# Recurrent and sparse latent-attention layer with output projection and final norm

A Trainium2 kernel in raw Bass, and a series of changes to it. Each change is traced through the code, then its result is given.

The kernel runs one program per engine inside a single `nc.Block`, and counted semaphores order all traffic between them. Each float32 operand of the input projections is split into a high float32r part by the Scalar engine and a low remainder by the Vector or GpSimd engine, and `triple` sums three matmuls per product into the `PJ` banks of PSUM. For the token index, tiles `T_QI` to `T_LRU - 1` each give two heads and 12 units: `score` writes a unit into `X[m % 2]`, `relus` writes its ReLU to `relu[m % 2]`, and `add_scores` adds it, weighted, into a slice of `scores`. These units are interleaved with the projection of the next tile. A gated recurrence over `G` groups, attention over `NH` heads and the output projection with its norm follow.

## The inputs

The reference program's inputs, by name, type and shape:

~~~text
x: float32 [1, 1024, 2048]
norm_g: float32 [1, 2048]
w_in: float32 [1, 2048, 5456]
conv_w: float32 [1, 4, 1024]
conv_b: float32 [1, 1024]
lru_wa: float32 [1, 8, 128, 128]
lru_ba: float32 [1, 1024]
lru_wx: float32 [1, 8, 128, 128]
lru_bx: float32 [1, 1024]
lru_lambda: float32 [1, 1024]
ckv_norm_g: float32 [1, 256]
idx_k_norm_g: float32 [1, 64]
idx_k_norm_b: float32 [1, 64]
w_uk: float32 [1, 8, 128, 256]
w_uv: float32 [1, 8, 256, 128]
w_out: float32 [1, 2048, 2048]
rel_bias: float32 [32, 8]
final_norm_g: float32 [2048]
~~~

## The kernel

This version passes the check below. Parts that the changes do not touch are left out, as marked.

~~~python
import math
from contextlib import ExitStack
import concourse.bass as bass
from concourse import mybir
F32 = mybir.dt.float32
F32R = mybir.dt.float32r
BF16 = mybir.dt.bfloat16
ALU = mybir.AluOpType
ACT = mybir.ActivationFunctionType
AX = mybir.AxisListType
ds = bass.ds
P = 128
D = 2048
S = 1024
KT = D // P
QB = S // P
LRU = 1024
G = LRU // P
CONV = 4
NH = 8
HD = 128
C = 256
CT = C // P
IH = 16
ID = 64
TOPK = 256
BUCKETS = 32
MAX_DIST = 128
EPS = 1e-6
NT = 512
COL_XA, COL_GA, COL_Q, COL_CKV, COL_GB, COL_QI, COL_KI = 0, 1024, 2048, 3072, 3328, 4352, 5376
KW = ID + IH
PIECES = 4
PK = KT // PIECES
T_KW, T_C, T_QI, T_LRU, T_ATT = 0, 1, 3, 11, 27
TILES = 43
PARS = (CONV + 4) * G + CT + 2
XB = 4
AHEAD = 3
FIRST_SCORED = TOPK // P
UNITS = 2 * (QB - FIRST_SCORED)
FULL = sum((q + 1) * P for q in range(QB))
OFF = [P * q * (q + 1) // 2 for q in range(QB)]
SCORED = FULL - OFF[FIRST_SCORED]
NEG = -3.0e38
TAKEN = -3.38e38
BIG = 1.0e30
ROUNDS = TOPK // 8
BR = 3 * P
OC = 512
OCH = D // OC
OPK = 2
OP = KT // OPK
HALF_T = 4
CHUNKS = 2 * OCH
def off(q):
    return OFF[q] - OFF[FIRST_SCORED]
class Tally:
    def __init__(self, sem):
        self.sem, self.base, self.n = sem, 0, 0
    def did(self, ins):
        ins.then_inc(self.sem, 1)
        self.n += 1
        return self.base + self.n
    def now(self):
        return self.base + self.n
    def enter(self, i, per):
        self.start, self.per = self.base + self.n, per
        self.base, self.n = self.start + i * per, 0
    def leave(self, count):
        assert self.n == self.per, (self.n, self.per)
        self.base, self.n = self.start + count * self.per, 0
def layer(nc, a, out):
    x, w_in, w_out = a["x"][0], a["w_in"][0], a["w_out"][0]
    yl_d = nc.dram_tensor("y_lru_dram", [G, P, S], F32).ap()
    q_d = nc.dram_tensor("q_dram", [NH, P, S], F32).ap()
    gate_d = nc.dram_tensor("gate_dram", [NH, P, S], F32).ap()
    c_d = nc.dram_tensor("c_dram", [CT, P, S], F32).ap()
    wk_d = nc.dram_tensor("wuk_dram", [NH, P, CT, HD], F32).ap()
    bias_h = nc.dram_tensor("bias_rows", [NH, P * BR], F32)
    bias_d = bias_h.ap()
    ctx = ExitStack()
    with ctx:
        def sem(name):
            return ctx.enter_context(nc.semaphore(name))
        def alloc(stack):
            return lambda name, shape, dt=F32: stack.enter_context(nc.sbuf_tensor(name, shape, dt))
# ... lines 88 to 92 left out
        par_t = sb("par_t", [P, PARS])
        conv_w = par_t[:, 0:CONV * G].rearrange("p (j g) -> p j g", g=G)
        lru_p = par_t[:, CONV * G:(CONV + 4) * G].rearrange("p (k g) -> p k g", g=G)
        c_g = par_t[:, PARS - 4:PARS - 2]
        k_gb = par_t[0:ID, PARS - 2:PARS]
        decay = sb("decay", [P, 2, G])
        sp_t = sb("sp_t", [P, 5, G])
        eps = sb("eps", [P, 1])
        pause = sb("pause", [P, 1])
        stat = sb("stat", [P, 3 * XB])
        w_nat = sb("w_nat", [P, QB, IH])
        sums = sb("sums", [P, QB, 3])
        ph = ExitStack()
        sbp = alloc(ph)
        w_raw = sbp("w_raw", [P, PIECES, PK, P])
        w_hi = sbp("w_hi", [P, PIECES, PK, P], F32R)
        w_lo = sbp("w_lo", [P, PIECES, PK, P], F32R)
        p0 = ExitStack()
        s0 = alloc(p0)
        xin = s0("xin", [P, XB, D])
        g_bc = s0("g_bc", [P, D])
        junk = s0("junk", [P, D], BF16)
        par_rows = s0("par_rows", [PARS, P])
        onehot = s0("onehot", [BUCKETS, BR])
        rel = s0("rel", [BUCKETS, NH])
# ... lines 118 to 212 left out
        PS = [ctx.enter_context(nc.psum_tensor(f"ps{i}", [P, S], F32)) for i in range(4)]
        PJ, X = PS[0:2], PS[2:4]
        PROB_AT = [15 * P, 16 * P, 18 * P, 8 * P, 0, 15 * P, 8 * P, 0]
        prob = [prob_sb[:, PROB_AT[q]:PROB_AT[q] + (q + 1) * P] for q in range(QB)]
        LG = [PS[0][:, 0:NT], PS[0][:, NT:S], PS[1][:, 0:NT], PS[1][:, NT:S], PS[2], PS[0], PS[1], PS[2]]
        LAST = [3, 4, 4, 5, 5, 4, 3, 3]
# ... lines 219 to 315 left out
        o_mm = sem("o_mm")
        o_add = sem("o_add")
        o_sq = sem("o_sq")
        f_tot = sem("f_tot")
        f_sd = sem("f_sd")
        f_out = sem("f_out")
        out_st = [sem(f"out_st{q}") for q in range(HALF_T)]
        act_step = sem("act_step")
        dve_step = sem("dve_step")
        pool_step = sem("pool_step")
        def x_bank(i, j):
            return (PS[2 * (i % 2) + j] if i < XB else X[j])[:, :]
        def out_piece(n):
            j = n // 2
            if n % 2 == 0:
                return wo_hi[:, j % 2, :, :], wo_lo[:, j % 2, :, :]
            return hT_hi[:, OPK * j:OPK * (j + 1), 0:OC], hT_lo[:, OPK * j:OPK * (j + 1), 0:OC]
        def w_rows(c0, n):
            v = w_in.rearrange("(j k p) e -> j p k e", j=PIECES, p=P)
            return [v[j, :, :, ds(c0, n)] for j in range(PIECES)]
        block = ctx.enter_context(nc.Block())
        @block.sync
        def _(sp):
            def weights(t, c0, n=P):
                for j, src in enumerate(w_rows(c0, n)):
                    sp.wait_ge(w_lo_s, 4 * t + j + 1)
                    sp.dma_start(w_raw[:, j, :, 0:n], src).then_inc(w_in_s[j], 16)
            def x_load(i):
                sp.dma_start(xin[:, i, :], x[i * P:(i + 1) * P, :]).then_inc(x_in[i], 16)
# ... lines 345 to 353 left out
            for name, n, m in [("conv_w", CONV * G, P), ("conv_b", G, P), ("lru_ba", G, P), ("lru_bx", G, P),
# ... lines 355 to 357 left out
                src = v.rearrange("j (g p) -> (j g) p", p=P) if len(v.shape) == 2 else v.rearrange("(g p) -> g p", p=m)
                sp.dma_start(par_rows[rows:rows + n, 0:m], src).then_inc(small_in, 16)
                rows += n
            weights(T_KW, COL_KI, KW)
            for i in range(QB - XB):
                sp.wait_ge(x_tp, 2 * i + 2)
                sp.dma_start(xin[:, i, :], x[(i + XB) * P:(i + XB + 1) * P, :]).then_inc(x_rest[i], 16)
            sp.wait_ge(bias_cp, 1)
            sp.dma_start(bias_d.rearrange("h (p m) -> h p m", p=P),
# ... lines 367 to 377 left out
            def lru_loads(g):
                weights(T_LRU + 2 * g, COL_XA + g * P)
                weights(T_LRU + 1 + 2 * g, COL_GA + g * P)
            def gate_loads(g):
                sp.wait_ge(gates_mm, g + 1)
                sp.dma_start(w_gates[:, 0, :], a["lru_wa"][0, ds(g, 1)].rearrange("o i j -> (o i) j")
                             ).then_inc(gw_in, 16)
                sp.dma_start(w_gates[:, 1, :], a["lru_wx"][0, ds(g, 1)].rearrange("o i j -> (o i) j")
                             ).then_inc(gw_in, 16)
            lru_loads(0)
            sp.wait_ge(ix_acc, 8 + 8 * UNITS)
            gate_loads(0)
            with sp.Fori(1, G) as g:
# ... lines 391 to 394 left out
            def att_loads(h):
                weights(T_ATT + 2 * h, COL_Q + h * P)
                weights(T_ATT + 1 + 2 * h, COL_GB + h * P)
            def att_stores(h):
                sp.wait_ge(pj_free[1], h + T_ATT // 2 + 2)
                sp.dma_start(q_d[ds(h, 1)].rearrange("o p s -> (o p) s"), av[:, :]).then_inc(q_st, 16)
                sp.wait_ge(pj_free[0], h + (T_ATT + 1) // 2 + 2)
                sp.dma_start(gate_d[ds(h, 1)].rearrange("o p s -> (o p) s"), rg[:, :]).then_inc(gate_st, 16)
            att_loads(0)
# ... lines 404 to 415 left out
            def kv_loads(h, p, early=False):
                sp.wait_ge(wk_lo_s, h + 1)
                sp.dma_start(wk[:, :, :], wk_d[ds(h, 1)].rearrange("o p t d -> (o p) t d")).then_inc(kv_ld[p], 16)
                if not early:
                    sp.wait_ge(kv_mm_s, 4 * h - 4)
                sp.dma_start(wv[p][:, :, :], a["w_uv"][0, ds(h, 1)].rearrange("o (t p) d -> (o p) t d", p=P)
                             ).then_inc(kv_ld[p], 16)
            def qb_loads(h, p):
                sp.dma_start(qT[p][:, :], q_d[ds(h, 1)].rearrange("o p s -> (o p) s")).then_inc(qb_ld[p], 16)
                src = bias_d[ds(h, 1), P - 1:P - 1 + P * (BR - 1)].rearrange("o (p m) -> (o p) m", p=P)[:, 0:2 * P]
                sp.dma_start(tb[p][:, :], src).then_inc(qb_ld[p], 16)
            def tail_loads(h):
                for k in range(2):
                    sp.wait_ge(yl_lo, 2 * h + k + 1)
                    sp.dma_start(yl_raw[:, :], yl_d[ds(h, 1), :, k * NT:(k + 1) * NT].rearrange(
                        "o p s -> (o p) s")).then_inc(yl_ld, 16)
            def head_loads(h, p):
                kv_loads(h, p)
                sp.wait_ge(lg_used, 8 * h - 8)
                qb_loads(h, p)
                tail_loads(h - 1)
# ... lines 437 to 455 left out
            def out_weights(cg, chunk, js=range(OP)):
                for j in js:
                    sp.wait_ge(wo_lo_s, 8 * cg + j + 1)
                    sp.dma_start(wo_raw[:, j % 4, :, :], v_out[j, :, :, ds(chunk * OC, OC)]
                                 ).then_inc(wo_in[j % 4], 16)
# ... lines 461 to 468 left out
            def token_rows(th, q):
                return slice((th * HALF_T + q) * P, (th * HALF_T + q + 1) * P)
            def residual(th, q):
                sp.dma_start(res[q], x[token_rows(th, q), :]).then_inc(res_in, 16)
            def stores(th):
                for q in range(HALF_T):
                    for k in range(2):
                        sp.wait_ge(f_out, 2 * (HALF_T * th + q) + k + 1)
                        half = slice(k * D // 2, (k + 1) * D // 2)
                        sp.dma_start(out[0, token_rows(th, q), half], res[q][:, half]).then_inc(out_st[q], 16)
# ... lines 479 to 501 left out
        def _(pool):
# ... lines 503 to 512 left out
            def low(t, n=P):
                for j in range(PIECES):
                    pool.wait_ge(w_hi_s, 4 * t + j + 1)
                    nc.gpsimd.tensor_tensor(w_lo[:, j, :, 0:n], w_raw[:, j, :, 0:n],
                                            w_hi[:, j, :, 0:n].bitcast(F32), ALU.subtract).then_inc(w_lo_s, 1)
# ... lines 518 to 522 left out
            def low_wk(h, p):
                pool.wait_ge(wk_hi_s, h + 1)
                nc.gpsimd.tensor_tensor(wk_lo[:, :, :], wk[:, :, :], wk_hi[:, :, :].bitcast(F32), ALU.subtract
                                        ).then_inc(wk_lo_s, 1)
# ... lines 527 to 530 left out
            def gate_loads(h):
                for r in range(4):
                    pool.wait_ge(o_used, 4 * h + r + 3)
                    pool.dma_start(gate[:, r % 2, :], gate_d[ds(h, 1), :, 2 * r * P:2 * (r + 1) * P].rearrange(
                        "o p s -> (o p) s")).then_inc(gate_ld[r % 2], 16)
# ... lines 536 to 547 left out
            for n in range(2 * OP):
                pool.wait_ge(wo_hi_s, OP * (CHUNKS - 2) + n + 1)
                hi, lo = out_piece(n)
                nc.gpsimd.tensor_tensor(lo, wo_raw[:, n % 4, :, :], hi.bitcast(F32), ALU.subtract).then_inc(wo_lo_s, 1)
        @block.scalar
        def _(act):
# ... lines 554 to 564 left out
            def square(i):
                act.wait_ge(x_in[i] if i < XB else x_rest[i - XB], 16)
                step.did(nc.scalar.activation(junk[:, :], xin[:, i % XB, :], ACT.Square,
                                              accum_out=stat[:, i % XB:i % XB + 1]))
            def root_x(i):
                act.wait_ge(act_step, i + 2)
                nc.scalar.activation(stat[:, XB + i % XB:XB + i % XB + 1], stat[:, i % XB:i % XB + 1], ACT.Sqrt,
                                     scale=1.0 / D, bias=eps[:, :]).then_inc(x_sd, 1)
            def high_x(i):
                for j in range(2):
                    act.wait_ge(x_tp, 2 * i + j + 1)
                    nc.scalar.activation(
                        hT_hi[:, 8 * j:8 * j + 8, i * P:(i + 1) * P],
                        x_bank(i, j).rearrange("p (t s) -> p t s", s=P), ACT.Copy).then_inc(h_hi, 1)
            def high(t, js=range(PIECES), n=P):
                for j in js:
                    act.wait_ge(w_in_s[j], 16 * t + 16)
                    act.wait_ge(w_used, 4 * t + j + 1)
                    nc.scalar.activation(w_hi[:, j, :, 0:n], w_raw[:, j, :, 0:n], ACT.Copy).then_inc(w_hi_s, 1)
            act.wait_ge(eps_made, 1)
            s = step.did(nc.scalar.activation(junk[:, 0:1], eps[:, :], ACT.Sqrt))
# ... lines 586 to 589 left out
            act.wait_ge(bias_mm, 1)
            nc.scalar.activation(bias_sb[:, :], X[0][0:NH, 0:BR], ACT.Copy).then_inc(bias_cp, 1)
            for i in range(QB):
                if i + 1 < QB:
# ... lines 594 to 600 left out
            act.wait_ge(small_tp, 1)
            nc.scalar.activation(par_t[:, :], X[1][:, 0:PARS], ACT.Copy).then_inc(small_cp, 1)
            act.wait_ge(bias_st, 16)
            act.wait_ge(w_used, done(0))
            nc.scalar.activation(kw_sb[:, :], PJ[0][0:KW, :], ACT.Copy).then_inc(pj_free[0], 1)
            high(2)
            act.wait_ge(w_used, done(1))
            nc.scalar.activation(c_sb[:, 0, :], PJ[1][:, :], ACT.Copy).then_inc(pj_free[1], 1)
            act.wait_ge(pj_free[1], 2)
            nc.scalar.activation(c_sq[:, 0, :], c_sb[:, 0, :], ACT.Square).then_inc(c_sq_s, 1)
            act.wait_ge(k_dev, 1)
            nc.scalar.activation(k_t[:, :], kw_sb[0:ID, :], ACT.Square).then_inc(k_sq, 1)
            high(3)
            act.wait_ge(w_used, done(2))
            nc.scalar.activation(c_sb[:, 1, :], PJ[0][:, :], ACT.Copy).then_inc(pj_free[0], 1)
            act.wait_ge(pj_free[0], 3)
            nc.scalar.activation(c_sq[:, 1, :], c_sb[:, 1, :], ACT.Square).then_inc(c_sq_s, 1)
            act.wait_ge(k_var, 1)
            nc.scalar.activation(k_t[:, :], X[1][0:ID, :], ACT.Sqrt, bias=eps[0:ID, :]).then_inc(k_sd, 1)
            act.wait_ge(k_nrm, 1)
            nc.scalar.activation(k_t[:, :], kw_sb[0:ID, :], ACT.Identity, scale=k_gb[:, 0:1],
                                 bias=k_gb[:, 1:2]).then_inc(k_ln, 1)
            act.wait_ge(k_ln, 1)
            nc.scalar.activation(ki_hi[0:ID, :], k_t[:, :], ACT.Copy).then_inc(k_ln, 1)
            nc.scalar.activation(ki_hi[ID:P, :], k_t[:, :], ACT.Copy).then_inc(k_ln, 1)
            high(4)
            act.wait_ge(sp_in, 1)
            nc.scalar.activation(sp_t[:, 1, :], sp_t[:, 0, :], ACT.Exp).then_inc(sp_exp, 1)
            act.wait_ge(c_var, 1)
            nc.scalar.activation(c_rs[:, :], X[1][:, :], ACT.Sqrt, bias=eps[:, :]).then_inc(c_sd, 1)
            act.wait_ge(ki_done, 2)
            act.wait_ge(w_tp, 1)
            def stacks(t, par):
                act.wait_ge(w_used, done(t))
                act.wait_ge(ix_mm, t * UNITS - UNITS * (T_QI - 1))
                nc.scalar.activation(stack_a[par][0:ID, :], PJ[par][0:ID, :], ACT.Copy).then_inc(st_hi, 1)
                nc.scalar.activation(stack_b[par][ID:P, :], PJ[par][ID:P, :], ACT.Copy).then_inc(st_hi, 1)
            def relus(t, ms):
                for m in ms:
                    q = FIRST_SCORED + m % (UNITS // 2)
                    w = (q + 1) * P
                    k = t * UNITS + (m - UNITS * T_QI)
                    act.wait_ge(ix_mm, k + 1 + 2 * UNITS)
                    act.wait_ge(ix_acc, k + 7)
                    nc.scalar.activation(relu[m % 2][:, 0:w], X[m % 2][:, 0:w], ACT.Relu).then_inc(ix_relu, 1)
            def act_b(t, par):
                stacks(t - 1, 1 - par)
                for j in range(PIECES):
                    high(t + 1, [j])
                    relus(t - 1, range(min(4 * j, UNITS), min(4 * j + 4, UNITS)))
            act_b(T_QI + 1, 0)
            act.wait_ge(c_st, 16 * CT)
# ... lines 653 to 655 left out
            act_b(T_LRU, 1)
            act.wait_ge(ix_acc, 8 + 8 * UNITS)
            act.wait_ge(dec_s, 1)
            def lru(g, first=False):
                par = lambda k: lru_p[:, k, ds(g, 1)]
                if not first:
                    high(g * 2 + (T_LRU + 1))
                act.wait_ge(w_used, g * 8 + done(T_LRU))
                act.wait_ge(y_lru, g + 1)
                nc.scalar.activation(xc[:, :], PJ[1][:, :], ACT.Identity, scale=conv_w[:, CONV - 1, ds(g, 1)],
                                     bias=par(0)).then_inc(xc0, 1)
                act.wait_ge(gw_in, g * 32 + 32)
                nc.scalar.activation(wg_hi[:, :, :], w_gates[:, :, :], ACT.Copy).then_inc(wg_hi_s, 1)
                act.wait_ge(pj_free[1], g + T_LRU // 2 + 2)
                nc.scalar.activation(xc_hi[:, :], xc[:, :], ACT.Copy).then_inc(xc_hi_s, 1)
                high(g * 2 + (T_LRU + 2))
                act.wait_ge(gates_mm, g + 2)
                nc.scalar.activation(rg[:, :], X[0][:, :], ACT.Sigmoid, bias=par(1)).then_inc(r_sig, 1)
                nc.scalar.activation(ig[:, :], X[1][:, :], ACT.Sigmoid, bias=par(2)).then_inc(i_sig, 1)
                act.wait_ge(y_st, 16 * g + 16)
                nc.scalar.activation(sg[:, :], PJ[0][:, :], ACT.Sigmoid).then_inc(g_sig, 1)
                act.wait_ge(r_sig, g + 1)
                nc.scalar.activation(th[:, :], rg[:, :], ACT.Tanh, scale=decay[:, 0, ds(g, 1)])
                s = step.did(nc.scalar.activation(av[:, :], rg[:, :], ACT.Exp, scale=decay[:, 1, ds(g, 1)]))
                act.wait_ge(act_step, s)
                nc.scalar.activation(rg[:, :], av[:, :], ACT.Square).then_inc(a_sq, 1)
                act.wait_ge(one_m, g + 1)
                nc.scalar.activation(th[:, :], th[:, :], ACT.Sqrt).then_inc(root, 1)
# ... lines 684 to 688 left out
            act.wait_ge(y_lru, G + 1)
            def high_wk(p, turn):
                act.wait_ge(kv_ld[p], turn * 32 + 32)
                nc.scalar.activation(wk_hi[:, :, :], wk[:, :, :], ACT.Copy).then_inc(wk_hi_s, 1)
            def att(h, last):
                high(h * 2 + (T_ATT + 1))
                act.wait_ge(w_used, h * 8 + done(T_ATT))
                act.wait_ge(q_st, h * 16 + 16)
                nc.scalar.activation(av[:, :], PJ[1][:, :], ACT.Copy, scale=-HD ** -0.5).then_inc(pj_free[1], 1)
                if not last:
                    high(h * 2 + (T_ATT + 2))
                else:
                    act.wait_ge(c_ld, 16)
                    act.wait_ge(w_used, 4 * (TILES - 1) + G // PK + 4)
                    nc.scalar.activation(c_hi, c_t[:, :, :], ACT.Copy).then_inc(c_hi_s, 1)
                    high_wk(0, 0)
                act.wait_ge(w_used, h * 8 + done(T_ATT + 1))
                act.wait_ge(pj_free[0], h + (T_ATT + 1) // 2 + 1)
                nc.scalar.activation(ig[:, :], PJ[0][:, :], ACT.Sigmoid).then_inc(d_sig, 1)
            att(0, False)
            for k in range(2):
# ... lines 710 to 717 left out
            def kv(h, p, part, ks=range(2)):
                for k in ks:
# ... lines 720 to 723 left out
                    else:
                        dst, src = vN[p][:, 4 * k:4 * k + 4, :], src.rearrange("p (t d) -> p t d", d=HD)
                    nc.scalar.activation(dst, src, ACT.Copy).then_inc(kv_cp, 1)
            def softexp(h, q):
                act.wait_ge(lg_used, 8 * h + q + 1)
                nc.scalar.activation(prob[q], prob[q], ACT.Exp, scale=-1.0,
                                     bias=sums[:, q, 0:1], accum_out=sums[:, q, 1:2]).then_inc(p_exp, 1)
            def p_copy(h, q):
                act.wait_ge(p_tp, 8 * h + q + 4)
                if q % 2 == 0:
                    act.wait_ge(ro_mm, 4 * h + q // 2 + 3)
                nc.scalar.activation(pT[(q // 2) % 2][:, 0:q + 1, (q % 2) * P:(q % 2) * P + P],
                                     LG[q][:, 0:(q + 1) * P].rearrange("p (t s) -> p t s", s=P),
                                     ACT.Copy).then_inc(p_cp, 1)
# ... lines 738 to 772 left out
            def out_high(cg, js):
                for j in js:
                    act.wait_ge(wo_in[j % 4], 32 * cg + 16 * (j // 4) + 16)
                    act.wait_ge(wo_used, 8 * cg + j + 1)
                    nc.scalar.activation(wo_hi[:, j % 2, :, :], wo_raw[:, j % 4, :, :], ACT.Copy
                                         ).then_inc(wo_hi_s, 1)
            def squares(cg, c, half=None):
                for q in range(HALF_T):
                    act.wait_ge(o_add, 4 * cg + q + 9)
# ... lines 782 to 788 left out
            def root_mean(q, n):
                act.wait_ge(f_tot, 1 if n > 1 else q + 2)
                nc.scalar.activation(fstat[:, 1, q:q + n], fstat[:, 0, q:q + n], ACT.Sqrt, scale=1.0 / D,
                                     bias=eps[:, :]).then_inc(f_sd, 1)
            out_high(0, range(2))
            def last_high(ns):
                for n in ns:
                    act.wait_ge(wo_in[n % 4], 32 * (CHUNKS - 2) + 16 * (n // 4) + 16)
                    if n % 2 == 0:
                        act.wait_ge(wo_used, OP * (CHUNKS - 2) + n // 2 + 1)
                    nc.scalar.activation(out_piece(n)[0], wo_raw[:, n % 4, :, :], ACT.Copy).then_inc(wo_hi_s, 1)
            with act.Fori(0, OCH - 1) as c:
                out_high(c, range(2, OP))
# ... lines 802 to 816 left out
        @block.tensor
        def _(pe):
            nc.tensor.sem_inc(w_used, PIECES)
            nc.tensor.sem_inc(wo_used, 2)
            nc.tensor.sem_inc(ix_mm, 2 * UNITS)
            nc.tensor.sem_inc(gates_mm, 1)
            nc.tensor.sem_inc(p_tp, 3)
            nc.tensor.sem_inc(ro_mm, 4)
            pe.wait_ge(bias_in, 32)
            nc.tensor.matmul(X[0][0:NH, 0:BR], rel[:, :], onehot[:, :], start=True, stop=True).then_inc(bias_mm, 1)
            pe.wait_ge(id_made, 1)
            pe.wait_ge(bias_cp, 1)
            def triple(o, j, k, n, m):
                kt = j * PK + k
                hi, lo = hT_hi[:, kt, n * NT:(n + 1) * NT], hT_lo[:, kt, n * NT:(n + 1) * NT]
                whi, wlo = w_hi[:, j, k, 0:m], w_lo[:, j, k, 0:m]
                nc.tensor.matmul(o, wlo, hi, start=(kt == 0), stop=False)
                nc.tensor.matmul(o, whi, lo, start=False, stop=False)
                return nc.tensor.matmul(o, whi, hi, start=False, stop=(kt == KT - 1))
            def turn_x(i):
                pe.wait_ge(x_norm, i + 1)
                for j in range(2):
                    pe.wait_ge(h_lo, 2 * i + j + (1 if i < XB else 3))
                    for n in range(8):
                        last = nc.tensor.transpose(x_bank(i, j)[:, n * P:(n + 1) * P],
                                                   xin[:, i % XB, (8 * j + n) * P:(8 * j + n + 1) * P], ident[:, :])
                    last.then_inc(x_tp, 1)
            for i in range(QB):
                turn_x(i)
                if i >= XB:
                    pe.wait_ge(h_lo, 4 + 2 * XB)
                    pe.wait_ge(w_lo_s, i - XB + 1 + PIECES)
                    for k in range(PK):
                        triple(PJ[0][0:KW, 0:NT], i - XB, k, 0, KW)
            pe.wait_ge(h_lo, 4 + 2 * QB)
            def project_tile(t, par, turn, m=P, between=None, ns=range(2)):
                pe.wait_ge(pj_free[par], turn + 1)
                for j in range(PIECES):
                    pe.wait_ge(w_lo_s, 4 * t + j + 1 + PIECES)
                    for k in range(PK):
                        kt = j * PK + k
                        for n in ns:
                            last = triple(PJ[par][0:m, n * NT:(n + 1) * NT], j, k, n, m)
                        if k == PK - 1:
                            last.then_inc(w_used, 1)
                        if between:
                            between(kt)
            project_tile(0, 0, 0, m=KW, ns=[1])
            pe.wait_ge(small_in, 16 * 8)
            nc.tensor.transpose(X[1][:, 0:PARS], par_rows[:, :], ident[0:PARS, 0:PARS]).then_inc(small_tp, 1)
            project_tile(1, 1, 0)
            pe.wait_ge(small_cp, 1)
            pe.wait_ge(pj_free[0], 2)
            pe.wait_ge(ones_made, 1)
            for n in range(2):
                last = nc.tensor.matmul(X[0][0:ID, n * NT:(n + 1) * NT], ones_k[:, :],
                                        kw_sb[0:ID, n * NT:(n + 1) * NT], start=True, stop=True)
            last.then_inc(k_mean, 1)
            project_tile(2, 0, 1)
            pe.wait_ge(k_sq, 1)
            for n in range(2):
                last = nc.tensor.matmul(X[1][0:ID, n * NT:(n + 1) * NT], ones_k[:, :],
                                        k_t[:, n * NT:(n + 1) * NT], start=True, stop=True)
            last.then_inc(k_var, 1)
            for q in range(QB):
                last = nc.tensor.transpose(X[0][:, q * IH:(q + 1) * IH], kw_sb[ID:KW, q * P:(q + 1) * P],
                                           ident[ID:KW, ID:KW])
            last.then_inc(w_tp, 1)
            project_tile(3, 1, 1)
            pe.wait_ge(c_sq_s, 2)
            pe.wait_ge(k_sd, 1)
            for n in range(2):
                for t in range(CT):
                    last = nc.tensor.matmul(X[1][:, n * NT:(n + 1) * NT], ones_c[:, :],
                                            c_sq[:, t, n * NT:(n + 1) * NT], start=(t == 0), stop=(t == CT - 1))
            last.then_inc(c_var, 1)
            def score(t, par, turn, ms, first=False):
                for m in ms:
                    q = FIRST_SCORED + m % (UNITS // 2)
                    w = (q + 1) * P
                    k = t * UNITS + (m - UNITS * T_QI)
                    if m == 0:
                        pe.wait_ge(pj_free[par], turn + 2)
                    if m == 0 and first:
                        pe.wait_ge(ki_done, 2)
                        pe.wait_ge(c_sd, 1)
                        pe.wait_ge(w_nat_s, 1)
                    pe.wait_ge(ix_relu, k + 1)
                    st = (stack_a, stack_b)[m // (UNITS // 2)][par]
                    for n in range(0, w, NT):
                        e = min(n + NT, w)
                        nc.tensor.matmul(X[m % 2][:, n:e], st[:, q * P:(q + 1) * P], ki_lo[:, n:e],
                                         start=True, stop=False)
                        last = nc.tensor.matmul(X[m % 2][:, n:e], st[:, q * P:(q + 1) * P], ki_hi[:, n:e],
                                                start=False, stop=True)
                    last.then_inc(ix_mm, 1)
            def step_b(t, par, turn, first=False):
                before = turn - 1 + par
                project_tile(t, par, turn, between=lambda kt: score(
                    t - 1, 1 - par, before, range(kt - 3, kt - 2) if 3 <= kt < UNITS + 3 else [], first))
            step_b(T_QI + 1, 0, 2, first=True)
            with pe.Fori(0, 3) as i:
                step_b(i * 2 + (T_QI + 2), 1, i + 2)
                step_b(i * 2 + (T_QI + 3), 0, i + 3)
            step_b(T_LRU, 1, T_LRU // 2)
            def lru(g, first=False):
                if not first:
                    project_tile(g * 2 + T_LRU, 1, g + T_LRU // 2)
                project_tile(g * 2 + (T_LRU + 1), 0, g + (T_LRU + 1) // 2)
                pe.wait_ge(gates_lo_s, g + 1)
                pe.wait_ge(i_sig, g + 1)
                for k in range(2):
                    for n in range(2):
                        o, tok = X[k][:, n * NT:(n + 1) * NT], slice(n * NT, (n + 1) * NT)
                        nc.tensor.matmul(o, wg_lo[:, k, :], xc_hi[:, tok], start=True, stop=False)
                        nc.tensor.matmul(o, wg_hi[:, k, :], xc_lo[:, tok], start=False, stop=False)
                        last = nc.tensor.matmul(o, wg_hi[:, k, :], xc_hi[:, tok], start=False, stop=True)
                last.then_inc(gates_mm, 1)
# ... lines 935 to 949 left out
            def keys(o, k):
                for t in range(CT):
                    hi, lo = (hT[:, G - CT + t, k * NT:(k + 1) * NT] for hT in (hT_hi, hT_lo))
                    nc.tensor.matmul(o, wk_lo[:, t, :], hi, start=(t == 0), stop=False)
                    nc.tensor.matmul(o, wk_hi[:, t, :], lo, start=False, stop=False)
                    last = nc.tensor.matmul(o, wk_hi[:, t, :], hi, start=False, stop=(t == CT - 1))
                return last
            def kv_mm(h, p, part, turn):
                if part == 0:
                    pe.wait_ge(wk_lo_s, h + 2)
                else:
                    pe.wait_ge(kv_ld[p], turn * 32 + 32)
                for k in range(2):
                    if part == 0:
# ... lines 964 to 975 left out
                    last.then_inc(kv_mm_s, 1)
            def logits(h, q, p, turn):
                w = (q + 1) * P
                if q == 0:
                    pe.wait_ge(qb_ld[p], turn * 32 + 32)
                    pe.wait_ge(kv_cp, 4 * h + 2)
                pe.wait_ge(p_cp, 8 * h + q + 5 - LAST[q])
# ... lines 983 to 987 left out
            def turn_p(h, q):
                pe.wait_ge(p_norm, 8 * h + q + 1)
                for t in range(q + 1):
                    last = nc.tensor.transpose(LG[q][:, t * P:(t + 1) * P], prob[q][:, t * P:(t + 1) * P],
                                               ident[:, :])
                last.then_inc(p_tp, 1)
# ... lines 994 to 1044 left out
            def banks(u, q):
                return PS[2 * u + q // 2][:, (q % 2) * NT:(q % 2) * NT + OC]
# ... lines 1047 to 1071 left out
            for q in range(HALF_T):
                pe.wait_ge(o_add, 4 * (CHUNKS - 1) + q + 1)
                for kt in range(KT):
                    if q == 0 and kt % OPK == 0:
                        pe.wait_ge(wo_lo_s, OP * (CHUNKS - 2) + 2 * (kt // OPK) + 6)
                    tok = slice((HALF_T + q) * P, (HALF_T + q + 1) * P)
                    whi, wlo = hT_hi[:, kt, 0:OC], hT_lo[:, kt, 0:OC]
# ... lines 1079 to 1084 left out
        def _(dve):
# ... lines 1086 to 1094 left out
            def chain(ins):
                dve.wait_ge(dve_step, step.did(ins))
            def hold():
                nc.vector.memset(pause[:, :], 0.0)
# ... lines 1099 to 1101 left out
            def norm_x(i):
                dve.wait_ge(x_sd, i + 1)
                root, inverse = (stat[:, k * XB + i % XB:k * XB + i % XB + 1] for k in (1, 2))
                chain(nc.vector.reciprocal(inverse, root))
                stt(xin[:, i % XB, :], xin[:, i % XB, :], inverse, g_bc[:, :], ALU.mult, ALU.mult
                    ).then_inc(x_norm, 1)
            def low_x(i):
                for j in range(2):
                    dve.wait_ge(h_hi, 2 * i + j + 1)
                    part = (slice(None), slice(8 * j, 8 * j + 8), slice(i * P, (i + 1) * P))
                    tt(hT_lo[part], x_bank(i, j).rearrange("p (t s) -> p t s", s=P),
                       hT_hi[part].bitcast(F32), ALU.subtract).then_inc(h_lo, 1)
            norm_x(0)
            for i in range(QB):
# ... lines 1116 to 1130 left out
            chain(nc.vector.tensor_scalar(sp_t[:, 2, :], sp_t[:, 4, :], 0.0, None, ALU.max))
            tt(sp_t[:, 0, :], sp_t[:, 4, :], lam, ALU.min).then_inc(sp_in, 1)
            dve.wait_ge(k_mean, 1)
            tt(kw_sb[0:ID, :], kw_sb[0:ID, :], X[0][0:ID, :], ALU.subtract).then_inc(k_dev, 1)
            dve.wait_ge(k_sd, 1)
            chain(nc.vector.reciprocal(k_t[:, :], k_t[:, :]))
            tt(kw_sb[0:ID, :], kw_sb[0:ID, :], k_t[:, :], ALU.mult).then_inc(k_nrm, 1)
            dve.wait_ge(w_tp, 1)
            nc.vector.tensor_scalar(w_nat[:, :, :], X[0][:, 0:QB * IH].rearrange("p (q h) -> p q h", h=IH),
                                    IH ** -0.5 * ID ** -0.5, None, ALU.mult).then_inc(w_nat_s, 1)
            dve.wait_ge(k_ln, 3)
            tt(ki_lo[0:ID, :], k_t[:, :], ki_hi[0:ID, :].bitcast(F32), ALU.subtract).then_inc(ki_done, 1)
            tt(ki_lo[ID:P, :], k_t[:, :], ki_hi[0:ID, :].bitcast(F32), ALU.subtract).then_inc(ki_done, 1)
            dve.wait_ge(sp_exp, 1)
            z, s_, q_, p_ = (sp_t[:, k, :] for k in (1, 3, 4, 0))
            chain(nc.vector.tensor_scalar(s_, z, 2.0, None, ALU.add))
            chain(nc.vector.reciprocal(s_, s_))
            chain(tt(s_, s_, z, ALU.mult))
            chain(tt(q_, s_, s_, ALU.mult))
            chain(nc.vector.tensor_scalar(p_, q_, 1.0 / 13, None, ALU.mult))
            for n in (11, 9, 7, 5, 3):
                chain(stt(p_, p_, 1.0 / n, q_, ALU.add, ALU.mult))
            chain(stt(p_, p_, 1.0, s_, ALU.add, ALU.mult))
            chain(stt(p_, p_, 2.0, sp_t[:, 2, :], ALU.mult, ALU.add))
            chain(nc.vector.tensor_scalar(decay[:, 0, :], p_, 8.0, None, ALU.mult))
            nc.vector.tensor_scalar(decay[:, 1, :], p_, -8.0, None, ALU.mult).then_inc(dec_s, 1)
            def stacks(t, par):
                dve.wait_ge(st_hi, t * 2 - 2 * (T_QI - 1))
                tt(stack_a[par][ID:P, :], PJ[par][0:ID, :], stack_a[par][0:ID, :].bitcast(F32), ALU.subtract)
                tt(stack_b[par][0:ID, :], PJ[par][ID:P, :], stack_b[par][ID:P, :].bitcast(F32), ALU.subtract
                   ).then_inc(pj_free[par], 1)
            def norm_latent(j):
                tok = slice(j * S // 4, (j + 1) * S // 4)
                if j == 0:
                    dve.wait_ge(c_sd, 1)
                chain(nc.vector.reciprocal(c_rs[:, tok], c_rs[:, tok]))
                for t in range(CT):
                    stt(c_sb[:, t, tok], c_sb[:, t, tok], c_g[:, t:t + 1], c_rs[:, tok], ALU.mult, ALU.mult
                        ).then_inc(c_done, 1)
            def add_scores(t, first=False):
                for m in range(UNITS):
                    if first and m % 2 == 1 and m < 8:
                        norm_latent(m // 2)
                    q = FIRST_SCORED + m % (UNITS // 2)
                    w = (q + 1) * P
                    k = t * UNITS + (m - UNITS * T_QI)
                    dve.wait_ge(ix_relu, k + 3)
                    dve.wait_ge(ix_acc, k + 3)
                    acc = scores[:, off(q):off(q) + w]
                    head = t * 2 + (m // (UNITS // 2) - 2 * T_QI)
                    stt(acc, relu[m % 2][:, 0:w], w_nat[:, q, ds(head, 1)], acc, ALU.mult, ALU.add
                        ).then_inc(ix_acc, 1)
            def dve_b(t, par, first=False):
                stacks(t - 1, 1 - par)
                add_scores(t - 1, first)
            dve_b(T_QI + 1, 0, first=True)
            with dve.Fori(0, 3) as i:
                dve_b(i * 2 + (T_QI + 2), 1)
                dve_b(i * 2 + (T_QI + 3), 0)
            stacks(T_QI + 7, 0)
            add_scores(T_QI + 7)
            dve.wait_ge(ix_acc, 8 + 8 * UNITS)
            def top_rounds(n):
                for _ in range(n):
# ... lines 1195 to 1204 left out
            with dve.Fori(0, G) as g:
# ... lines 1206 to 1208 left out
                for n in (1, 2, 3):
# ... lines 1210 to 1213 left out
                    else:
                        tap.then_inc(pj_free[1], 1)
                dve.wait_ge(wg_hi_s, g + 1)
                tt(wg_lo[:, :, :], w_gates[:, :, :], wg_hi[:, :, :].bitcast(F32), ALU.subtract)
                dve.wait_ge(xc_hi_s, g + 1)
                tt(xc_lo[:, :], xc[:, :], xc_hi[:, :].bitcast(F32), ALU.subtract).then_inc(gates_lo_s, 1)
                top_rounds(per)
                dve.wait_ge(a_sq, g + 1)
# ... lines 1222 to 1224 left out
                dve.wait_ge(g_sig, g + 1)
                tt(sg[:, :], PJ[0][:, :], sg[:, :], ALU.mult).then_inc(pj_free[0], 1)
                dve.wait_ge(root, g + 1)
                chain(nc.vector.memset(th[:, 0:1], 1.0))
                chain(tt(ig[:, :], ig[:, :], th[:, :], ALU.mult))
                chain(nc.vector.tensor_tensor_scan(rg[:, :], av[:, :], ig[:, :], 0.0, ALU.mult, ALU.add))
                tt(sg[:, :], sg[:, :], rg[:, :], ALU.mult).then_inc(y_lru, 1)
                step.leave(G)
            dve.wait_ge(y_lru, G + 1)
            def finish_gate(h):
                dve.wait_ge(d_sig, h + 1)
                dve.wait_ge(gate_st, h * 16 + 16)
                tt(rg[:, :], PJ[0][:, :], ig[:, :], ALU.mult).then_inc(pj_free[0], 1)
            with dve.Fori(0, NH - 1) as h:
                step.enter(h, 12 * per)
# ... lines 1240 to 1251 left out
            finish_gate(NH - 1)
            def softmin(h, q, p, turn):
                w = (q + 1) * P
                n = min(w, 2 * P)
                if q == 0:
                    dve.wait_ge(qb_ld[p], turn * 32 + 32)
                dve.wait_ge(lg_mm, 8 * h + q + 1)
                lg = LG[q]
# ... lines 1260 to 1265 left out
            def normalise(h, q):
                dve.wait_ge(p_exp, 8 * h + q + 1)
                chain(nc.vector.reciprocal(sums[:, q, 2:3], sums[:, q, 1:2]))
                nc.vector.tensor_scalar(prob[q], prob[q], sums[:, q, 2:3], None, ALU.mult).then_inc(p_norm, 1)
            def gated(h, r):
                dve.wait_ge(ro_mm, 4 * h + r + 5)
                dve.wait_ge(gate_ld[r % 2], h * 32 + 16 * (r // 2) + 16)
                dve.wait_ge(y_att, 4 * h + r + 1)
                tt(yf[:, :], X[1][:, (r % 2) * NT:(r % 2) * NT + 2 * P], gate[:, r % 2, :], ALU.mult).then_inc(o_used, 1)
            def cut_y(h, r):
                tok = slice(2 * r * P, 2 * (r + 1) * P)
                dve.wait_ge(o_used, 4 * h + r + 5)
                y3 = yf[:, :].rearrange("p (o s) -> p o s", o=1)
                chain(nc.vector.tensor_copy(hT_hi[:, ds(h + G, 1), tok], y3))
                tt(hT_lo[:, ds(h + G, 1), tok], y3, hT_hi[:, ds(h + G, 1), tok].bitcast(F32), ALU.subtract
                   ).then_inc(y_att, 1)
            def low_y(h, k):
                dve.wait_ge(yl_hi, 2 * h + k + 1)
                piece = (slice(None), ds(h, 1), slice(k * NT, (k + 1) * NT))
                tt(hT_lo[piece], yl_raw[:, :].rearrange("p (o s) -> p o s", o=1),
                   hT_hi[piece].bitcast(F32), ALU.subtract).then_inc(yl_lo, 1)
# ... lines 1287 to 1362 left out
_INS = ["x", "norm_g", "w_in", "conv_w", "conv_b", "lru_wa", "lru_ba", "lru_wx", "lru_bx", "lru_lambda",
        "ckv_norm_g", "idx_k_norm_g", "idx_k_norm_b", "w_uk", "w_uv", "w_out", "rel_bias", "final_norm_g"]
def kernel(**inputs):
# ... lines 1366 to 1372 left out
    for name, v in values.items():
        arrays[f"in_{name}"] = v
        aps[name] = nc.dram_tensor(f"in_{name}", v.shape, mybir.dt.from_np(v.dtype), kind="ExternalInput").ap()
    out = nc.dram_tensor("out_0", (1, S, D), F32, kind="ExternalOutput").ap()
# ... lines 1377 to 1380 left out
~~~

## The check

Each version is built for the chip and then run in the instruction-level simulator with its race detector on. The run must end, and the outputs must be finite and agree with the reference within bounds. A version can fail by a data race (a PSUM bank conflict among them), a semaphore race, a deadlock, NaN or inf, wrong values, a read of memory that it has not written, or a refusal by the build. The simulator fills memory that was never written with NaN and refuses most reads of bytes that still belong to an earlier tile.

## Change 1, to the kernel above

~~~diff
--- before.py
+++ after.py
@@ -1171,7 +1171,7 @@
                 for m in range(UNITS):
                     if first and m % 2 == 1 and m < 8:
                         norm_latent(m // 2)
-                    q = FIRST_SCORED + m % (UNITS // 2)
+                    q = FIRST_SCORED + m // 2
                     w = (q + 1) * P
                     k = t * UNITS + (m - UNITS * T_QI)
                     dve.wait_ge(ix_relu, k + 3)
~~~

The change makes add_scores take its query block q from m // 2 instead of m % (UNITS // 2), leaving relus, score and head as they were. Two things are to be checked: whether relu[m % 2][:, 0:w] holds the block and head that add_scores assigns to the same m, and whether the ix_acc wait at k + 3 covers the previous write to the same slice of scores.

`relus` and `score` take block 2 + m % 6, since `UNITS` is 12, while `add_scores` now takes block 2 + m // 2. Unit 1 fills `relu[1]` with block 3 and is added into block 2. Unit 10 fills `relu[0]` with block 6, 896 columns, and is read 1024 wide, although no even unit ever fills more than 896. The head, taken from `m // (UNITS // 2)` in `score` and `add_scores` alike, still matches what the buffer holds, but for units 1 to 10 the block does not.

Eight calls of `add_scores` add 96 to `ix_acc`, and the closing wait is `8 + 8 * UNITS`, so the count starts at 8 and k + 3 covers units up to k - 6. Each unit's relu waits for k + 7, which extends this to unit k - 2. Units 2j and 2j + 1 now share a slice, so unit k - 1 is not covered.

In the first tile `norm_latent`, with its `chain` wait, separates units 0 and 1 up to 6 and 7. Nothing separates 8 and 9: unit 9 reads block 6 of `scores` with unit 8's write unordered. The Trainium skill's VectorE page says the drain between operations does not make this safe. The race precedes unit 10's unwritten read, and the wrong sums would show only in the final comparison.

Verdict: it fails with a data race.

Result: the version failed with a data race.

~~~text
RaceCondition: Single-core race (core 0)
READ(scores) without proper synchronization with prior op WRITE(scores) which is DVE instruction #89, but this READ is only synchronized with DVE instructions through #88.
Prior Instruction I-6755 : DVE TensorScalarPtr wait:S[ix_acc]>=11 out=[dt.float32@scores_set+2304:[[4224, 128], [1, 896]]] in=[dt.float32@relu0_set:[[1024, 128], [1, 896]], dt.float32@w_nat_set+97:[[128, 128], [1, 1]], dt.float32@scores_set+2304:[[4224, 128], [1, 896]]] op0=AluOpType.mult reverse0=False op1=AluOpType.add reverse1=False apply_transpose=False is_tensor_scalar_addr=False is_scalar_tensor_tensor=True is_tensor_tensor_scan=False negate_second_output=False  update:S[ix_acc]++1
[cut]
~~~

## Change 2, to the kernel above

~~~diff
--- before.py
+++ after.py
@@ -637,7 +637,7 @@
                 nc.scalar.activation(stack_b[par][ID:P, :], PJ[par][ID:P, :], ACT.Copy).then_inc(st_hi, 1)
             def relus(t, ms):
                 for m in ms:
-                    q = FIRST_SCORED + m % (UNITS // 2)
+                    q = FIRST_SCORED + m // 2
                     w = (q + 1) * P
                     k = t * UNITS + (m - UNITS * T_QI)
                     act.wait_ge(ix_mm, k + 1 + 2 * UNITS)
@@ -890,30 +890,33 @@
                     last = nc.tensor.matmul(X[1][:, n * NT:(n + 1) * NT], ones_c[:, :],
                                             c_sq[:, t, n * NT:(n + 1) * NT], start=(t == 0), stop=(t == CT - 1))
             last.then_inc(c_var, 1)
-            def score(t, par, turn, ms, first=False):
-                for m in ms:
-                    q = FIRST_SCORED + m % (UNITS // 2)
-                    w = (q + 1) * P
-                    k = t * UNITS + (m - UNITS * T_QI)
-                    if m == 0:
-                        pe.wait_ge(pj_free[par], turn + 2)
-                    if m == 0 and first:
-                        pe.wait_ge(ki_done, 2)
-                        pe.wait_ge(c_sd, 1)
-                        pe.wait_ge(w_nat_s, 1)
-                    pe.wait_ge(ix_relu, k + 1)
-                    st = (stack_a, stack_b)[m // (UNITS // 2)][par]
-                    for n in range(0, w, NT):
-                        e = min(n + NT, w)
-                        nc.tensor.matmul(X[m % 2][:, n:e], st[:, q * P:(q + 1) * P], ki_lo[:, n:e],
-                                         start=True, stop=False)
-                        last = nc.tensor.matmul(X[m % 2][:, n:e], st[:, q * P:(q + 1) * P], ki_hi[:, n:e],
-                                                start=False, stop=True)
-                    last.then_inc(ix_mm, 1)
+            def score(t, par, turn, r, first=False):
+                q = FIRST_SCORED + r
+                w = (q + 1) * P
+                tok = slice(q * P, (q + 1) * P)
+                k = t * UNITS + (2 * r - UNITS * T_QI)
+                if r == 0:
+                    pe.wait_ge(pj_free[par], turn + 2)
+                if r == 0 and first:
+                    pe.wait_ge(ki_done, 2)
+                    pe.wait_ge(c_sd, 1)
+                    pe.wait_ge(w_nat_s, 1)
+                pe.wait_ge(ix_relu, k + 2)
+                chunks = [(n, min(n + NT, w)) for n in range(0, w, NT)]
+                for x, st in zip(X, (stack_a[par], stack_b[par])):
+                    for n, e in chunks:
+                        nc.tensor.matmul(x[:, n:e], st[:, tok], ki_hi[:, n:e], start=True, stop=False)
+                for n, e in chunks:
+                    one = nc.tensor.matmul(X[0][:, n:e], stack_a[par][0:ID, tok], ki_lo[0:ID, n:e],
+                                           start=False, stop=True)
+                    two = nc.tensor.matmul(X[1][:, n:e], stack_b[par][ID:P, tok], ki_lo[ID:P, n:e],
+                                           start=False, stop=True)
+                one.then_inc(ix_mm, 1)
+                two.then_inc(ix_mm, 1)
             def step_b(t, par, turn, first=False):
                 before = turn - 1 + par
-                project_tile(t, par, turn, between=lambda kt: score(
-                    t - 1, 1 - par, before, range(kt - 3, kt - 2) if 3 <= kt < UNITS + 3 else [], first))
+                project_tile(t, par, turn, between=lambda kt: score(t - 1, 1 - par, before, (kt - 3) // 2, first)
+                             if kt in range(3, UNITS + 3, 2) else None)
             step_b(T_QI + 1, 0, 2, first=True)
             with pe.Fori(0, 3) as i:
                 step_b(i * 2 + (T_QI + 2), 1, i + 2)
@@ -1171,13 +1174,13 @@
                 for m in range(UNITS):
                     if first and m % 2 == 1 and m < 8:
                         norm_latent(m // 2)
-                    q = FIRST_SCORED + m % (UNITS // 2)
+                    q = FIRST_SCORED + m // 2
                     w = (q + 1) * P
                     k = t * UNITS + (m - UNITS * T_QI)
                     dve.wait_ge(ix_relu, k + 3)
                     dve.wait_ge(ix_acc, k + 3)
                     acc = scores[:, off(q):off(q) + w]
-                    head = t * 2 + (m // (UNITS // 2) - 2 * T_QI)
+                    head = t * 2 + (m % 2 - 2 * T_QI)
                     stt(acc, relu[m % 2][:, 0:w], w_nat[:, q, ds(head, 1)], acc, ALU.mult, ALU.add
                         ).then_inc(ix_acc, 1)
             def dve_b(t, par, first=False):
~~~

The change computes both heads of a query block back to back in score, relus and add_scores, and multiplies ki_lo with only the high rows of stack_a and stack_b. Two things are to be checked: whether score's ix_relu wait at k + 2 frees both banks of X, and whether add_scores' ix_acc wait at k + 3 covers the last write to the same acc.

`add_scores` reads unit k's relu after `dve.wait_ge(ix_relu, k + 3)`, with one increment per relu, so two counts precede unit 0. In `score`, k is the even unit 2r. `X[0]` was last read by relu k - 2 and `X[1]` by relu k - 1, and k + 2 means that relus 0 to k - 1 are done. Both banks are free.

`ix_acc` starts at 8, because eight calls add 96 and the closing wait is `8 + 8 * UNITS`. The wait at k + 3 therefore covers units up to k - 6. The wait on unit k's own relu, which itself waited for `ix_acc` at k + 7, covers up to k - 2. An even unit follows the last write to its slice by 11 units and is safe. An odd unit follows it by one and is not.

In the first tile `norm_latent` and its `chain` wait stand before units 1, 3, 5 and 7. Before unit 9 nothing does. Unit 9 reads and writes the 896 columns of block 6 in `scores` that unit 8 has just been issued to write. The Trainium skill's VectorE page states that such a same-engine read can be stale without a semaphore, so the read of `scores` is a race.

Verdict: it fails with a data race.

Result: the version failed with a data race.

~~~text
RaceCondition: Single-core race (core 0)
READ(scores) without proper synchronization with prior op WRITE(scores) which is DVE instruction #89, but this READ is only synchronized with DVE instructions through #88.
Prior Instruction I-6707 : DVE TensorScalarPtr wait:S[ix_acc]>=11 out=[dt.float32@scores_set+2304:[[4224, 128], [1, 896]]] in=[dt.float32@relu0_set:[[1024, 128], [1, 896]], dt.float32@w_nat_set+96:[[128, 128], [1, 1]], dt.float32@scores_set+2304:[[4224, 128], [1, 896]]] op0=AluOpType.mult reverse0=False op1=AluOpType.add reverse1=False apply_transpose=False is_tensor_scalar_addr=False is_scalar_tensor_tensor=True is_tensor_tensor_scan=False negate_second_output=False  update:S[ix_acc]++1
[cut]
~~~

## Change 3, to the kernel above

~~~diff
--- before.py
+++ after.py
@@ -39,6 +39,10 @@
 AHEAD = 3
 FIRST_SCORED = TOPK // P
 UNITS = 2 * (QB - FIRST_SCORED)
+SKIP = FIRST_SCORED * P
+IXN = (S - SKIP) // 2
+ALL_TOKENS = [(0, 0, NT), (NT, NT, NT)]
+IX_TOKENS = [(0, SKIP, IXN), (NT, SKIP + IXN, IXN)]
 FULL = sum((q + 1) * P for q in range(QB))
 OFF = [P * q * (q + 1) // 2 for q in range(QB)]
 SCORED = FULL - OFF[FIRST_SCORED]
@@ -102,6 +106,7 @@
         stat = sb("stat", [P, 3 * XB])
         w_nat = sb("w_nat", [P, QB, IH])
         sums = sb("sums", [P, QB, 3])
+        sb("line_pad", [P, 8])
         ph = ExitStack()
         sbp = alloc(ph)
         w_raw = sbp("w_raw", [P, PIECES, PK, P])
@@ -325,6 +330,10 @@
         pool_step = sem("pool_step")
         def x_bank(i, j):
             return (PS[2 * (i % 2) + j] if i < XB else X[j])[:, :]
+        def scored(stack, rows):
+            return stack[rows, SKIP:S].rearrange("p (n s) -> p n s", s=IXN)
+        def projected(par, rows):
+            return PJ[par][rows, :].rearrange("p (n s) -> p n s", s=NT)[:, :, 0:IXN]
         def out_piece(n):
             j = n // 2
             if n % 2 == 0:
@@ -633,8 +642,9 @@
             def stacks(t, par):
                 act.wait_ge(w_used, done(t))
                 act.wait_ge(ix_mm, t * UNITS - UNITS * (T_QI - 1))
-                nc.scalar.activation(stack_a[par][0:ID, :], PJ[par][0:ID, :], ACT.Copy).then_inc(st_hi, 1)
-                nc.scalar.activation(stack_b[par][ID:P, :], PJ[par][ID:P, :], ACT.Copy).then_inc(st_hi, 1)
+                a, b = slice(0, ID), slice(ID, P)
+                nc.scalar.activation(scored(stack_a[par], a), projected(par, a), ACT.Copy).then_inc(st_hi, 1)
+                nc.scalar.activation(scored(stack_b[par], b), projected(par, b), ACT.Copy).then_inc(st_hi, 1)
             def relus(t, ms):
                 for m in ms:
                     q = FIRST_SCORED + m % (UNITS // 2)
@@ -826,9 +836,9 @@
             nc.tensor.matmul(X[0][0:NH, 0:BR], rel[:, :], onehot[:, :], start=True, stop=True).then_inc(bias_mm, 1)
             pe.wait_ge(id_made, 1)
             pe.wait_ge(bias_cp, 1)
-            def triple(o, j, k, n, m):
+            def triple(o, j, k, tok, m):
                 kt = j * PK + k
-                hi, lo = hT_hi[:, kt, n * NT:(n + 1) * NT], hT_lo[:, kt, n * NT:(n + 1) * NT]
+                hi, lo = hT_hi[:, kt, tok], hT_lo[:, kt, tok]
                 whi, wlo = w_hi[:, j, k, 0:m], w_lo[:, j, k, 0:m]
                 nc.tensor.matmul(o, wlo, hi, start=(kt == 0), stop=False)
                 nc.tensor.matmul(o, whi, lo, start=False, stop=False)
@@ -847,21 +857,21 @@
                     pe.wait_ge(h_lo, 4 + 2 * XB)
                     pe.wait_ge(w_lo_s, i - XB + 1 + PIECES)
                     for k in range(PK):
-                        triple(PJ[0][0:KW, 0:NT], i - XB, k, 0, KW)
+                        triple(PJ[0][0:KW, 0:NT], i - XB, k, slice(0, NT), KW)
             pe.wait_ge(h_lo, 4 + 2 * QB)
-            def project_tile(t, par, turn, m=P, between=None, ns=range(2)):
+            def project_tile(t, par, turn, m=P, between=None, parts=ALL_TOKENS):
                 pe.wait_ge(pj_free[par], turn + 1)
                 for j in range(PIECES):
                     pe.wait_ge(w_lo_s, 4 * t + j + 1 + PIECES)
                     for k in range(PK):
                         kt = j * PK + k
-                        for n in ns:
-                            last = triple(PJ[par][0:m, n * NT:(n + 1) * NT], j, k, n, m)
+                        for at, tok, n in parts:
+                            last = triple(PJ[par][0:m, at:at + n], j, k, slice(tok, tok + n), m)
                         if k == PK - 1:
                             last.then_inc(w_used, 1)
                         if between:
                             between(kt)
-            project_tile(0, 0, 0, m=KW, ns=[1])
+            project_tile(0, 0, 0, m=KW, parts=ALL_TOKENS[1:])
             pe.wait_ge(small_in, 16 * 8)
             nc.tensor.transpose(X[1][:, 0:PARS], par_rows[:, :], ident[0:PARS, 0:PARS]).then_inc(small_tp, 1)
             project_tile(1, 1, 0)
@@ -882,7 +892,7 @@
                 last = nc.tensor.transpose(X[0][:, q * IH:(q + 1) * IH], kw_sb[ID:KW, q * P:(q + 1) * P],
                                            ident[ID:KW, ID:KW])
             last.then_inc(w_tp, 1)
-            project_tile(3, 1, 1)
+            project_tile(T_QI, 1, 1, parts=IX_TOKENS)
             pe.wait_ge(c_sq_s, 2)
             pe.wait_ge(k_sd, 1)
             for n in range(2):
@@ -910,15 +920,15 @@
                         last = nc.tensor.matmul(X[m % 2][:, n:e], st[:, q * P:(q + 1) * P], ki_hi[:, n:e],
                                                 start=False, stop=True)
                     last.then_inc(ix_mm, 1)
-            def step_b(t, par, turn, first=False):
+            def step_b(t, par, turn, first=False, parts=IX_TOKENS):
                 before = turn - 1 + par
                 project_tile(t, par, turn, between=lambda kt: score(
-                    t - 1, 1 - par, before, range(kt - 3, kt - 2) if 3 <= kt < UNITS + 3 else [], first))
+                    t - 1, 1 - par, before, range(kt - 3, kt - 2) if 3 <= kt < UNITS + 3 else [], first), parts=parts)
             step_b(T_QI + 1, 0, 2, first=True)
             with pe.Fori(0, 3) as i:
                 step_b(i * 2 + (T_QI + 2), 1, i + 2)
                 step_b(i * 2 + (T_QI + 3), 0, i + 3)
-            step_b(T_LRU, 1, T_LRU // 2)
+            step_b(T_LRU, 1, T_LRU // 2, parts=ALL_TOKENS)
             def lru(g, first=False):
                 if not first:
                     project_tile(g * 2 + T_LRU, 1, g + T_LRU // 2)
@@ -1156,8 +1166,9 @@
             nc.vector.tensor_scalar(decay[:, 1, :], p_, -8.0, None, ALU.mult).then_inc(dec_s, 1)
             def stacks(t, par):
                 dve.wait_ge(st_hi, t * 2 - 2 * (T_QI - 1))
-                tt(stack_a[par][ID:P, :], PJ[par][0:ID, :], stack_a[par][0:ID, :].bitcast(F32), ALU.subtract)
-                tt(stack_b[par][0:ID, :], PJ[par][ID:P, :], stack_b[par][ID:P, :].bitcast(F32), ALU.subtract
+                a, b = slice(0, ID), slice(ID, P)
+                tt(scored(stack_a[par], b), projected(par, a), scored(stack_a[par], a).bitcast(F32), ALU.subtract)
+                tt(scored(stack_b[par], a), projected(par, b), scored(stack_b[par], b).bitcast(F32), ALU.subtract
                    ).then_inc(pj_free[par], 1)
             def norm_latent(j):
                 tok = slice(j * S // 4, (j + 1) * S // 4)
~~~

The change projects and stacks the T_QI tiles for tokens SKIP to S only, as two runs of IXN columns, and adds a line_pad buffer. Two things are to be checked: whether scored and projected pair each token with its column and fill all that score reads of stack_a and stack_b, and whether every tile whose PJ is read in full is projected with ALL_TOKENS.

`SKIP` is 256 and `IXN` 384. `IX_TOKENS` puts tokens 256 to 639 into `PJ` columns 0 to 383 and tokens 640 to 1023 into columns 512 to 895, each run inside one PSUM bank. `projected` cuts the 1024 columns into two groups of 512 and keeps 384 of each. `scored` cuts stack columns 256 to 1023 into two groups of 384. Group and offset agree, so each token lands in its own stack column. `score` reads `q * P` to `(q + 1) * P` for q from 2 to 7, exactly columns 256 to 1023, and both row halves are filled by the two `stacks`.

`project_tile(T_QI, ...)` and the `step_b` calls for tiles 4 to 10 use `IX_TOKENS`, and only `projected` reads their `PJ`. Tile 0 gets tokens 0 to 511 from the earlier loop and the rest from `ALL_TOKENS[1:]`. Tiles 1 and 2, those in `lru` and the attention tiles, whose calls the diff does not touch, take the default `ALL_TOKENS`, and tile 11, read whole into `xc`, passes it explicitly.

The counts on `w_used`, `st_hi` and `pj_free` are unchanged. `line_pad` has no reader.

Verdict: it passes the check.

Result: the version passed the check.
